# A change to a kernel

A Trainium2 kernel in Tile. Each change is traced through the code before it is run; then its result is given, and at the end why.

## The inputs

From the reference program:

~~~python
D_MODEL = 1024
BATCH = 1
SEQ = 1024
DEPTH = 1
DEC_BATCH = 8
DEC_SEQ = 4
PAST_LEN = 8192
PAGE_SIZE = 128
M_HEADS = 4
M_DK = D_MODEL // 8
M_DV = D_MODEL // 8
M_WIDTH = M_HEADS * M_DV
M_CHUNK = 128
A_HEADS = 8
A_KV_HEADS = 2
A_GROUP = A_HEADS // A_KV_HEADS
A_HEAD_DIM = 64
A_WIDTH = A_HEADS * A_HEAD_DIM
A_KV_WIDTH = A_KV_HEADS * A_HEAD_DIM
WINDOW = 128
ROT_DIM = A_HEAD_DIM // 4
ROPE_THETA = 500000.0
NORM_EPS = 1e-6
IN_SIZES = (M_HEADS * M_DK, M_HEADS * M_DK, M_WIDTH, M_HEADS, M_HEADS, M_WIDTH, M_WIDTH,
            A_WIDTH, A_KV_WIDTH, A_KV_WIDTH, A_WIDTH, D_MODEL, D_MODEL)
IN_COLS = sum(IN_SIZES)
kernel_name = 'hybrid_mlstm_swa_sink_step'
_drawn_inputs = setup_inputs
def setup_inputs(seed: int = 0) -> dict:
    key = jax.random.key(seed)
    ks = jax.random.split(key, 24)
    f32 = jnp.float32
    cw = min(WINDOW, PAST_LEN)
    nrm = lambda k, shape, s: jax.random.normal(k, shape, f32) * s
    b_f = jnp.linspace(3.0, 6.0, M_HEADS, dtype=f32)[None, :] + nrm(ks[17], (DEPTH, M_HEADS), 0.1)
    return {
        'x_prompt': nrm(ks[0], (BATCH, SEQ, D_MODEL), 1.0),
        'x_sample': nrm(ks[1], (DEC_BATCH, DEC_SEQ, D_MODEL), 1.0),
        'state_C': nrm(ks[2], (DEPTH, DEC_BATCH, M_HEADS, M_DK, M_DV), 1.0),
        'state_n': nrm(ks[3], (DEPTH, DEC_BATCH, M_HEADS, M_DK), 1.0),
        'state_m': jax.random.uniform(ks[4], (DEPTH, DEC_BATCH, M_HEADS), f32, 0.0, 2.0),
        'cache_k': nrm(ks[5], (DEPTH, DEC_BATCH, cw, A_KV_HEADS, A_HEAD_DIM), 1.0),
        'cache_v': nrm(ks[6], (DEPTH, DEC_BATCH, cw, A_KV_HEADS, A_HEAD_DIM), 1.0),
        'c_prompt': nrm(ks[7], (BATCH, D_MODEL), 1.0),
        'c_sample': nrm(ks[8], (DEC_BATCH, D_MODEL), 1.0),
        'w_ada': nrm(ks[9], (DEPTH, D_MODEL, 3 * D_MODEL), 0.5 * D_MODEL ** -0.5),
        'b_ada': nrm(ks[10], (DEPTH, 3 * D_MODEL), 0.02),
        'g_norm': 1.0 + nrm(ks[11], (DEPTH, D_MODEL), 0.02),
        'w_in': nrm(ks[12], (DEPTH, D_MODEL, IN_COLS), D_MODEL ** -0.5),
        'b_igate': nrm(ks[13], (DEPTH, M_HEADS), 0.1) - 1.0,
        'b_fgate': b_f,
        'g_mnorm': 1.0 + nrm(ks[14], (DEPTH, M_WIDTH), 0.02),
        'sinks': nrm(ks[15], (DEPTH, A_HEADS), 1.0),
        'w_m_out': nrm(ks[16], (DEPTH, M_WIDTH, D_MODEL), M_WIDTH ** -0.5),
        'w_a_out': nrm(ks[18], (DEPTH, A_WIDTH, D_MODEL), A_WIDTH ** -0.5),
        'w_out': nrm(ks[19], (DEPTH, D_MODEL, D_MODEL), D_MODEL ** -0.5),
        'g_final': 1.0 + nrm(ks[20], (D_MODEL,), 0.02),
    }
def setup_inputs(seed=0):
    import zlib
    import numpy as np
    out = dict(_drawn_inputs(seed))
    spreads = {}
    factors = {}
    for name, (base, spread) in spreads.items():
        noise = np.random.default_rng([zlib.crc32(name.encode()), seed]).standard_normal(out[name].shape)
        drawn = base * np.exp(spread * noise) if base else spread * noise
        out[name] = __import__('jax').numpy.asarray(drawn.astype(out[name].dtype))
    for name, factor in factors.items():
        out[name] = (out[name] * factor).astype(out[name].dtype)
    return out
~~~

## The kernel

This version passes the check below. Parts that the changes do not touch are left out, as marked.

~~~python
from contextlib import ExitStack
import numpy as np
import concourse.bacc as bacc
import concourse.bass as bass
import concourse.tile as tile
from concourse import mybir
from concourse.bass_utils import run_bass_kernel_spmd
F32 = mybir.dt.float32
F32R = mybir.dt.float32r
I32 = mybir.dt.int32
BF16 = mybir.dt.bfloat16
AF = mybir.ActivationFunctionType
ALU = mybir.AluOpType
AX = mybir.AxisListType
PSUM = bass.MemoryType.PSUM
DRAM = bass.MemoryType.DRAM
D = 1024
SEQ = 1024
NB = 8
NT = 4
NS = NB * NT
T = SEQ + NS
NH = 4
PAST = 8192
WIN = 128
EPS = 1e-6
NEG = -1e30
KT = D // 128
PIECES = ((0, 384), (384, 384), (768, 288))
GROUPS = ((0, 1, 2), (3, 4, 5), (6, 7))
C_ID, C_S9, C_TRI, C_CM, C_AM, C_TS, C_CS, C_RS, C_S32, C_BM = 0, 128, 137, 265, 393, 649, 681, 713, 745, 777
C_END = 785
def shape_constants():
# ... lines 34 to 41 left out
    s = np.arange(NS)
    ok = (s[:, None] // NT == s[None] // NT) & (s[:, None] <= s[None])
    c[:NS, C_TS:C_TS + NS] = ok
    c[:NS, C_CS:C_CS + NS] = np.where(ok, 0, NEG)
    c[:NH, C_RS:C_RS + NS] = np.where(s % NT == 0, NEG, 0)[None]
    for r in range(9):
        c[r::32, C_S9 + r] = 1
    for r in range(NS):
        c[r::32, C_S32 + r] = 1
    c[:NS, C_BM:C_BM + NB] = s[:, None] // NT == np.arange(NB)[None]
    inv = (f(500000.0) ** (-np.arange(0, 16, 2, dtype=f) / f(16))).astype(f)
    pos = np.concatenate([np.arange(SEQ), PAST + s % NT]).astype(f)
    ang = (pos[None, :] * inv[:, None]).astype(f)
    cs, sn = np.cos(ang).astype(f), np.sin(ang).astype(f)
# ... lines 56 to 62 left out
    r = np.arange(128)
    t = r % NT
    sm = np.full((128, 2, WIN + NS), NEG, f)
    for u in range(2):
        b = u * 4 + r // 32
        sm[:, u, :WIN] = np.where(np.arange(WIN)[None] > t[:, None], 0, NEG)
        sm[:, u, WIN:] = np.where((s[None] // NT == b[:, None]) & (s[None] % NT <= t[:, None]), 0, NEG)
    return c, rope, sm
def job_columns():
    o = np.cumsum([0, 512, 512, 512, 4, 4, 512, 512, 512, 128, 128, 512, 1024])
    mq, mk, mv, mi, mf, mo, mz, aq, ak, av, az, gm, ga = (int(v) for v in o)
    i = np.arange(128)
    pair = lambda g: (i // 64 * 4 + g) * 64 + i % 64
    cols = {("ak", 0): ak + i, ("av", 0): av + i}
    for g in range(4):
# ... lines 78 to 82 left out
    for d in range(KT):
        cols["ga", d] = ga + d * 128 + i
        cols["gm", d] = gm + d * 128 + i
    return cols, np.arange(mi, mi + 8), np.concatenate([pair(g) for g in range(4)])
JOBS = {n: i for i, n in enumerate(job_columns()[0])}
class Side:
    def __init__(self, limits):
        self.now = 0.0
        self.streams = {n: {"max": m, "gap": g, "wait": [], "live": [], "next": 0.0} for n, (m, g) in limits.items()}
    def add(self, stream, gen):
        self.streams[stream]["wait"].append(gen)
    def step(self, st, item):
        try:
            item[1] = self.now + next(item[0])
        except StopIteration:
            st["live"].remove(item)
    def tick(self):
        for st in self.streams.values():
            if st["wait"] and len(st["live"]) < st["max"] and self.now >= st["next"]:
                st["live"].append([st["wait"].pop(0), self.now])
                st["next"] = self.now + st["gap"]
            for item in list(st["live"]):
                if self.now >= item[1]:
                    self.step(st, item)
                    break
    def finish(self, *names):
        for n in names:
            st = self.streams[n]
            while st["wait"] or st["live"]:
                if not st["live"]:
                    st["live"].append([st["wait"].pop(0), self.now])
                item = st["live"][0]
                self.now = max(self.now, item[1])
                self.step(st, item)
def body(tc, a):
    nc = tc.nc
    with ExitStack() as ctx:
        cp = ctx.enter_context(tc.tile_pool(name="cp", bufs=1))
        sp = ctx.enter_context(tc.tile_pool(name="sp", bufs=1))
        ps = ctx.enter_context(tc.tile_pool(name="ps", bufs=1, space=PSUM))
        dp = ctx.enter_context(tc.tile_pool(name="dp", bufs=1, space=DRAM))
        def pg(shape, name):
            return ps.tile(shape, F32, tag="g", bufs=2, name=name)
        def pa(shape, name):
            return ps.tile(shape, F32, tag="a", bufs=2, name=name)
        def pb(shape, name):
            return ps.tile(shape, F32, tag="b", bufs=2, name=name)
        def po(shape, name):
            return ps.tile(shape, F32, tag="o", bufs=2, name=name)
        def zt(shape, name, dt=F32):
            return sp.tile(shape, dt, tag="z", bufs=20, name=name)
        def ht(shape, name, dt=F32):
            return sp.tile(shape, dt, tag="half", bufs=7, name=name)
        def sm(shape, name, bufs=3, dt=F32):
            return sp.tile(shape, dt, tag=name, bufs=bufs, name=name)
        V, S, G = nc.vector, nc.scalar, nc.gpsimd
        dma = nc.sync.dma_start
        side = Side({"m": (1, 0.0), "a": (2, 6.0), "x": (1, 0.0)})
        last_pe = [None]
        def in_order(ins):
            i = getattr(ins, "ins", ins)
            if last_pe[0] is not None:
                tc.add_manual_dep(i, last_pe[0].name, mybir.DependencyInfo(
                    mybir.DependencyClass.NoSync, mybir.DependencyReason.DATA), reason="order of the products")
            last_pe[0] = i
        def mm(out, lhsT, rhs, start, stop, share=1):
            n = int(np.prod(rhs.shape[1:]))
            side.now += max(n, 250) / 2400 if rhs.dtype == F32R else max(n * 4 // share, 128) / 2400
            in_order(nc.tensor.matmul(out, lhsT, rhs, start=start, stop=stop))
        def tr(out, in_, idn):
            side.now += 0.11
            in_order(nc.tensor.transpose(out, in_, idn))
        def recip_sqrt(v, shape, name):
            yi = sm(shape, name + "_y", 2)
            w = sm(shape, name + "_w", 2)
            V.tensor_scalar(yi.bitcast(I32), v.bitcast(I32), 1, None, op0=ALU.logical_shift_right)
            V.tensor_scalar(yi.bitcast(I32), yi.bitcast(I32), -1, 0x5F3759DF, op0=ALU.mult, op1=ALU.add)
            V.tensor_scalar(v, v, -0.5, None, op0=ALU.mult)
            for _ in range(3):
                V.tensor_tensor(w, yi, yi, op=ALU.mult)
                V.tensor_tensor(w, w, v, op=ALU.mult)
                V.scalar_tensor_tensor(yi, w, 1.5, yi, op0=ALU.add, op1=ALU.mult)
            return yi
        cst = cp.tile([128, C_END], F32, name="cst")
        dma(cst[:, :C_TRI], a["cst"][:, :C_TRI])
        ident = cst[:, C_ID:C_ID + 128]
        tri = cst[:, C_TRI:C_TRI + 128]
        cmask = cst[:, C_CM:C_CM + 128]
        amask = cst[:, C_AM:C_AM + 256]
        ones = tri[:1]
        cT = ht([128, KT, 9], "cT")
        dma(cT, a["cT"])
        vec = cp.tile([128, 36], F32, name="vec")
        dma(vec, a["vec"])
        gmn, bada, gnorm = vec[:, 0:4], vec[:, 4:28], vec[:, 28:36]
        def load_x(p):
            kn = 2 if p < 2 else 3
            ts = []
            for k in range(0, KT, kn):
                m = min(kn, KT - k)
                t = zt([128, m, PIECES[p][1]], f"x{p}_{k}")
                dma(t, a[f"xT{p}"][:, k:k + m])
                ts += [t[:, i] for i in range(m)]
            return ts
        xT = [load_x(p) for p in range(3)]
        ct = ht([128, KT, 9], "ct")
        S.activation(ct, cT, AF.Tanh, scale=0.5)
        V.scalar_tensor_tensor(ct, ct, 1.0, cT, op0=ALU.add, op1=ALU.mult)
        c32 = cp.tile([128, KT, 32], F32, name="c32")
        V.memset(c32, 0.0)
        V.tensor_scalar(c32[:, :, 0:9], ct, 0.5, None, op0=ALU.mult)
        def ada_load(chunk, name):
            raws = []
            for kk in range(KT // 2):
                raw = zt([128, 2, 512], f"adar_{name}{kk}")
                dma(raw, a["w_ada"][chunk, :, 2 * kk:2 * kk + 2])
                raws.append(raw)
            return raws
        def ada_chunk(raws, name, done):
            acc = pb([128, 512], f"ada_{name}")
            for k in range(KT):
                j = 32 * (k % 4)
                mm(acc[j:j + 32], c32[:, k], raws[k // 2][:, k % 2], start=(k < 4), stop=(k >= 4))
                yield 1.0
            mS = ht([128, 512], f"adas_{name}")
            S.copy(mS, acc)
            yield 2.5
            tp = pb([128, 4, 9], f"adat_{name}")
            for j in range(4):
                mm(tp[:, j], mS[:, j * 128:(j + 1) * 128], cst[:, C_S9:C_S9 + 9], start=True, stop=True)
            done(tp)
        A = cp.tile([128, KT, 9], F32, name="A")
        B = cp.tile([128, KT, 9], F32, name="B")
        gateT = cp.tile([128, KT, 9], F32, name="gateT")
        b1 = cp.tile([128, KT], F32, name="b1")
        V.tensor_scalar(b1, bada[:, 8:16], 1.0, None, op0=ALU.add)
        V.tensor_scalar(gmn, gmn, 0.5, None, op0=ALU.mult)
        def bc9(v, j):
            return v[:, 4 * j:4 * j + 4].unsqueeze(2).to_broadcast((128, 4, 9))
        def scale_done(j):
            def f(tp):
                o = A[:, 4 * j:4 * j + 4]
                V.tensor_tensor(o, tp, bc9(b1, j), op=ALU.add)
                V.tensor_tensor(o, o, bc9(gnorm, j), op=ALU.mult)
            return f
        def shift_done(j):
            return lambda tp: V.tensor_tensor(B[:, 4 * j:4 * j + 4], tp, bc9(bada[:, 0:8], j), op=ALU.add)
        def gate_done(j):
            return lambda tp: V.tensor_tensor(gateT[:, 4 * j:4 * j + 4], tp, bc9(bada[:, 16:24], j), op=ALU.add)
        hh = sp.tile([128, KT, T], F32R, tag="hh", bufs=1, name="hh")
        hl = sp.tile([128, KT, T], F32R, tag="hl", bufs=1, name="hl")
        one = cp.tile([128, 128], F32, name="one")
        V.memset(one, 1.0)
        def x_sq(p):
            c0, n = PIECES[p]
            acc = po([128, 384], f"xs{p}")
            for k in range(KT):
                sq = ht([128, 384], "xsq")
                S.activation(sq[:, :n], xT[p][k], AF.Square)
                j = 32 * (k % 4)
                mm(acc[j:j + 32, :n], one[:, 0:32], sq[:, :n], start=(k < 4), stop=(k >= 4))
            sums = ht([128, 384], "xsum")
            S.copy(sums[:, :n], acc[:, :n])
            return sums
        def x_rs(ps_, sums):
            blocks = [(p, i, min(128, PIECES[p][1] - i * 128)) for p in ps_ for i in range(3)]
            nb = len(blocks)
            cols = pg([128, nb], f"xc{ps_[0]}")
            for j, (p, i, m) in enumerate(blocks):
                mm(cols[:m, j:j + 1], sums[p][:, i * 128:i * 128 + m], cst[:, C_S9:C_S9 + 1], start=True, stop=True)
            ssq = cp.tile([128, nb], F32, name=f"ssq{nb}")
            if m < 128:
                V.memset(ssq[:, nb - 1:nb], 1.0)
                V.tensor_scalar(ssq[:m, nb - 1:nb], cols[:m, nb - 1:nb], 1.0 / D, EPS, op0=ALU.mult, op1=ALU.add)
            full = nb - (m < 128)
            V.tensor_scalar(ssq[:, :full], cols[:, :full], 1.0 / D, EPS, op0=ALU.mult, op1=ALU.add)
            rs = recip_sqrt(ssq, [128, nb], f"xr{nb}")
            dgs = {p: ht([128, 384], f"xdg{p}") for p in ps_}
            for j, (p, i, m) in enumerate(blocks):
                V.tensor_scalar(dgs[p][:m, i * 128:i * 128 + m], ident[:m, :m], rs[:m, j:j + 1], None, op0=ALU.mult)
            return dgs
        def x_rows(p, dg):
            rows = (pa, pa, pg)[p]([128, 384], f"xb{p}")
            for i in range(3):
                m = min(128, PIECES[p][1] - i * 128)
                c = slice(i * 128, i * 128 + m)
                mm(rows[:, c], one[:m], dg[:m, c], start=True, stop=True)
            return rows
        def x_mul(p, rows, ks):
            for k in ks:
                V.tensor_tensor(xT[p][k], xT[p][k], rows[:, :PIECES[p][1]], op=ALU.mult)
        def h_part(k, p):
            c0, n = PIECES[p]
            m = n if p < 2 else 256
            x = xT[p][k]
            S.activation(x[:, :m], x[:, :m], AF.Identity, bias=B[:, k, 0:1], scale=A[:, k, 0:1])
            if p == 2:
                xv = x[:, 256:288].rearrange("p (b t) -> p b t", t=NT)
                bb = lambda m: m[:, k, 1:9].unsqueeze(2).to_broadcast((128, NB, NT))
                V.tensor_tensor(xv, xv, bb(A), op=ALU.mult)
                V.tensor_tensor(xv, xv, bb(B), op=ALU.add)
            V.tensor_copy(hh[:, k, c0:c0 + n], x)
            V.tensor_tensor(hl[:, k, c0:c0 + n], x, hh[:, k, c0:c0 + n].bitcast(F32), op=ALU.subtract)
        def weights(src, kn, name):
            raw = sp.tile([128, kn, 128], F32, tag="wr", bufs=2, name="wr_" + name)
            dma(raw, src)
            return raw, kn, name
        def split_weights(raw, kn, name, eng):
            lo = sp.tile([128, kn, 128], F32R, tag="wl", bufs=2, name="wl_" + name)
            hi = sp.tile([128, kn, 128], F32R, tag="wh", bufs=2, name="wh_" + name)
            S.copy(hi, raw)
            eng.tensor_tensor(lo, raw, hi.bitcast(F32), op=ALU.subtract)
            return hi, lo
        banks = [pg]
        def piece(w, rh, rl, kn, name, p, evac):
            wh, wl = w
            c0, n = PIECES[p]
            banks.append(banks.pop(0))
            acc = banks[-1]([128, 384], f"g_{name}{p}")
            o = acc[:, :n]
# ... lines 303 to 309 left out
            side.tick()
        h_hi = lambda k, c0, n: hh[:, k, c0:c0 + n]
        h_lo = lambda k, c0, n: hl[:, k, c0:c0 + n]
        ready, loaded = {}, {}
        def preload(n):
            if n[0] in ("w_mo", "w_ao"):
                loaded[n] = weights(a[n[0]][n[1]], 4, f"{n[0]}{n[1]}")
            else:
                loaded[n] = weights(a["w1"][JOBS[n]], KT, f"{n[0]}{n[1]}")
        def prefetch(n, eng=V):
            if n is not None and n not in ready:
                if n not in loaded:
                    preload(n)
                ready[n] = split_weights(*loaded.pop(n), eng)
        order = []
        def job_part(n, p, evac, rh=h_hi, rl=h_lo, kn=KT):
            piece(ready[n], rh, rl, kn, f"{n[0]}{n[1]}", p, evac)
        def job(n, evac, rh=h_hi, rl=h_lo, kn=KT):
            prefetch(n)
            i = order.index(n)
            prefetch(order[i + 1] if i + 1 < len(order) else None)
            for p in range(3):
                job_part(n, p, evac, rh, rl, kn)
            del ready[n]
        def gate_load():
            w = ht([128, KT, 32], "wg")
            G.memset(w, 0.0)
            dma(w[:, :, 0:8], a["wg"])
            bias = cp.tile([128, 8], F32, name="gbias")
            dma(bias[:, 0:4], a["b_igate"].to_broadcast((128, 4)))
            dma(bias[:, 4:8], a["b_fgate"].to_broadcast((128, 4)))
            return w, bias
        def gate_piece(w, zg, p):
            c0, n = PIECES[p]
            acc = pg([128, 384], f"gg{p}")
            for k in range(KT):
                j = 32 * (k % 4)
                mm(acc[j:j + 32, :n], w[:, k], xT[p][k], start=(k < 4), stop=(k >= 4))
            S.copy(zg[:, c0:c0 + n], acc[:, :n])
        st = {}
        def gates(zg, bias):
            gp = pb([128, 9, 8], "gp")
            for c in range(9):
                n = 128 if c < 8 else NS
                mm(gp[:n, c], zg[:, c * 128:c * 128 + n], cst[:, C_S9:C_S9 + 8], start=True, stop=True)
            ig = cp.tile([128, 36], F32, name="ig")
            x = cp.tile([128, 36], F32, name="fx")
            for t, o in ((ig, 0), (x, 4)):
                V.memset(t, 0.0)
                V.tensor_tensor(t[:, 0:32].rearrange("p (h c) -> p h c", c=8),
                                gp[:, 0:8, o:o + 4].rearrange("p c h -> p h c"),
                                bias[:, o:o + 4].unsqueeze(2).to_broadcast((128, 4, 8)), op=ALU.add)
                V.tensor_tensor(t[:NS, 32:36], gp[:NS, 8, o:o + 4], bias[:NS, o:o + 4], op=ALU.add)
            e = cp.tile([128, 36], F32, name="fe")
            S.activation(e, x, AF.Abs)
            S.activation(e, e, AF.Exp, scale=-1.0)
            r = cp.tile([128, 36], F32, name="fr")
            q = cp.tile([128, 36], F32, name="fq")
            lf = cp.tile([128, 36], F32, name="lf")
# ... lines 369 to 382 left out
            an = cp.tile([128, 36], F32, name="an")
# ... lines 384 to 395 left out
            aTs = cp.tile([NH, NS], F32, name="aTs")
            bTs = cp.tile([NH, NS], F32, name="bTs")
# ... lines 398 to 407 left out
            row = cp.tile([1, 64], F32, name="row")
            V.tensor_copy(row, rp[:1, 0:64])
            am, bl = row[:, 0:32], row[:, 32:64]
            d0 = cp.tile([1, 32], F32, name="d0")
            d1 = cp.tile([1, 32], F32, name="d1")
# ... lines 413 to 418 left out
            mn = cp.tile([1, 32], F32, name="mn")
            V.tensor_tensor_scan(mn, d0, d1, 0.0, ALU.add, ALU.max)
            dma(a["m_p"], mn.rearrange("p (h c) -> p h c", c=8)[:, :, 7])
            mr = cp.tile([1, 64], F32, name="mr")
# ... lines 423 to 430 left out
            bcs = cp.tile([128, 65], F32, name="bcs")
# ... lines 432 to 436 left out
            nmd = dp.tile([32, 128], F32, name="nmd")
            wid = dp.tile([32, 128], F32, name="wid")
            dma(nmd, nm)
            dma(wid, wi)
            wend = cp.tile([128, 32], F32, name="wend")
            V.tensor_tensor(wend, an[:, 0:32], bcs[:, 0:32], op=ALU.subtract)
            S.activation(wend, wend, AF.Exp)
            dec = cp.tile([128, 32], F32, name="dec")
# ... lines 445 to 451 left out
            fl = cp.tile([128, 32], F32, name="fl")
            V.tensor_copy(fl, fp[:, 0:32])
            m0 = cp.tile([NH, NB], F32, name="m0")
            dma(m0, a["m0T"])
            cms = cp.tile([NH, NS], F32, name="cms")
# ... lines 457 to 460 left out
            sx = cp.tile([NH, 3, NS], F32, name="sx")
# ... lines 462 to 467 left out
            mle = cp.tile([NH, NS], F32, name="mle")
# ... lines 469 to 472 left out
            sxd = dp.tile([NH, 3, NS], F32, name="sxd")
            dma(sxd, sx)
            sxb = cp.tile([128, NH, 3, NS], F32, name="sxb")
# ... lines 476 to 480 left out
            fls = cp.tile([NS, 8], F32, name="fls")
            V.tensor_copy(fls, fq[:NS, 0:8])
            wes = cp.tile([NS, 4], F32, name="wes")
# ... lines 484 to 486 left out
        at = {}
        shuf = [8, 9, 10, 11, 12, 13, 14, 15, 0, 1, 2, 3, 4, 5, 6, 7] + list(range(16, 32))
        def attention_begin():
# ... lines 490 to 494 left out
            at["sink"] = cp.tile([128, 2, 4], F32, name="sink")
            dma(at["sink"], a["sinks"].to_broadcast((128, 8)).rearrange("p (k g) -> p k g", g=4))
            at["qpad"] = cp.tile([128, NB, 2, 4, NT], F32, name="qpad")
            G.memset(at["qpad"], 0.0)
            at["kTs"] = cp.tile([128, NS], F32, name="kTs")
            at["vns"] = cp.tile([NS, 128], F32, name="vns")
            at["kns"] = cp.tile([NS, 128], F32, name="kns")
        def rope(x, c0, n, dst):
            t = ht([128, 384], "ropet")[:, :n]
            V.stream_shuffle(t, x, shuf)
            V.tensor_tensor(t, t, at["sin"][:, c0:c0 + n], op=ALU.mult)
            G.tensor_tensor(x, x, at["cos"][:, c0:c0 + n], op=ALU.mult)
            m = min(n, SEQ - c0)
            V.tensor_tensor(dst[:, c0:c0 + m], x[:, :m], t[:, :m], op=ALU.add)
            return t
        half_rows = slice(0, 64), slice(64, 128)
        def ev_ak(p, acc, c0, n):
            k = ht([128, 384], "kr")[:, :n]
            S.copy(k, acc[:, :n])
            t = rope(k, c0, n, at["k"])
            if p == 2:
                V.tensor_tensor(at["kTs"], k[:, 256:288], t[:, 256:288], op=ALU.add)
        def ev_av(p, acc, c0, n):
            if p == 0:
                at["vT"] = zt([128, T], "vT")
            V.tensor_copy(at["vT"][:, c0:c0 + n], acc[:, :n])
        def kv_turn():
            kT, kTs, vT, vn, kns, vns = (at.pop(n) if n == "vT" else at[n] for n in ("k", "kTs", "vT", "vn", "kns", "vns"))
            for u in range(2):
                tp = pb([128, 4, 128], f"vtp{u}")
                for j in range(4):
                    tr(tp[:, j], vT[:, (u * 4 + j) * 128:(u * 4 + j + 1) * 128], ident)
                S.copy(vn[:, u * 4:u * 4 + 4], tp)
                yield 6.0
            tp = pb([128, 3, 128], "kvtp")
            tr(tp[:, 0], kT[:, SEQ - 128:SEQ], ident)
            tr(tp[:NS, 1], kTs, ident)
            tr(tp[:NS, 2], vT[:, SEQ:T], ident)
            kl = ht([128, 128], "kl")
            V.tensor_copy(kl, tp[:, 0])
            V.tensor_copy(kns, tp[:NS, 1])
            V.tensor_copy(vns, tp[:NS, 2])
            dma(a["k_p"], kl)
            dma(a["v_p"], vn[:, 7])
            dma(a["k_s"][0:124], a["cache_k"][4:128])
            dma(a["v_s"][0:124], a["cache_v"][4:128])
            dma(a["k_s"][124:128].rearrange("t b e -> b t e"), kns)
            dma(a["v_s"][124:128].rearrange("t b e -> b t e"), vns)
# ... lines 543 to 598 left out
            def ev_q(p, acc, c0, n):
                q = ht([128, 384], "aq")[:, :n]
                S.activation(q, acc[:, :n], AF.Copy, scale=0.125)
                t = rope(q, c0, n, qT)
                if p == 2:
                    v3 = lambda x, r: x[r, 256:288].rearrange("p (b t) -> p b t", t=NT)
                    for kv, r in enumerate(half_rows):
                        V.tensor_tensor(at["qpad"][r, :, kv, g], v3(q, r), v3(t, r), op=ALU.add)
            def ev_z(p, acc, c0, n):
                t = ht([128, 384], "zt")
                S.activation(t[:, :n], acc[:, :n], AF.Tanh, scale=0.5)
                V.scalar_tensor_tensor(s[:, c0:c0 + n], t[:, :n], 1.0, acc[:, :n], op0=ALU.add, op1=ALU.mult)
# ... lines 611 to 615 left out
        def sample_attention():
# ... lines 617 to 619 left out
            sinkr = cp.tile([128, 1], F32, name="sinkr")
# ... lines 621 to 640 left out
            mx = cp.tile([128, 2], F32, name="mxs")
# ... lines 642 to 644 left out
            nmx = cp.tile([128, 4], F32, name="nmxs")
            V.tensor_scalar(nmx[:, 0:2], mx, -1.0, None, op0=ALU.mult)
            V.tensor_scalar(nmx[:, 2:4], nmx[:, 0:2], sinkr, None, op0=ALU.add)
            den = cp.tile([128, 2], F32, name="dens")
# ... lines 649 to 675 left out
        qs = cp.tile([128, NH, NS], F32, name="qs")
        ks = cp.tile([128, NH, NS], F32, name="ks")
        vs = cp.tile([128, NH, NS], F32, name="vs")
        def factors(dot, fl_, ssq, shape, name):
            den = sm(shape, name + "den", 2)
            V.scalar_tensor_tensor(den, dot, -1.0, dot, op0=ALU.mult, op1=ALU.max)
            V.tensor_tensor(den, den, fl_, op=ALU.max)
            V.reciprocal(den, den)
            v = sm(shape, name + "v", 2)
            V.tensor_tensor(v, den, den, op=ALU.mult)
            V.tensor_tensor(v, v, ssq, op=ALU.mult)
            V.tensor_scalar(v, v, 1.0 / 128, EPS, op0=ALU.mult, op1=ALU.add)
            r = recip_sqrt(v, shape, name + "r")
            V.tensor_tensor(den, den, r, op=ALU.mult)
            return den
        def head_jobs(h):
            q = zt([128, SEQ], f"mq{h}")
            k = zt([128, SEQ], f"mk{h}")
            v = zt([128, SEQ], f"mv{h}")
            def keep(dst, smp, scale, eng):
                def ev(p, acc, c0, n):
                    m = n if p < 2 else 256
                    for o, i in ((dst[:, c0:c0 + m], acc[:, :m]),) + (((smp[:, h], acc[:, 256:288]),) if p == 2 else ()):
                        if eng == "v":
                            V.tensor_copy(o, i)
                        else:
                            S.activation(o, i, AF.Copy, scale=scale)
                return ev
# ... lines 704 to 707 left out
            def ev_o(p, acc, c0, n):
                S.activation(gt[:, c0:c0 + n], acc[:, :n], AF.Tanh, scale=0.5)
            def ev_z(p, acc, c0, n):
                t = ht([128, 384], "mzt")
                S.activation(t[:, :n], acc[:, :n], AF.Tanh, scale=0.5)
                V.scalar_tensor_tensor(t[:, :n], t[:, :n], 1.0, acc[:, :n], op0=ALU.add, op1=ALU.mult)
                go = gt[:, c0:c0 + n]
                V.scalar_tensor_tensor(go, go, 1.0, t[:, :n], op0=ALU.add, op1=ALU.mult)
# ... lines 716 to 720 left out
        def head(h, q, k, v, gt):
            an, wend, dec, fl = st["an"], st["wend"], st["dec"], st["fl"]
            C = [None]
# ... lines 724 to 752 left out
            def stage_b(p):
# ... lines 754 to 756 left out
                S_ = pa([128, 3, 128], f"S{h}_{p}")
# ... lines 758 to 792 left out
            def stage_d(p):
                cs = GROUPS[p]
                m = len(cs)
                c0, w = cs[0] * 128, m * 128
                ns = w_.pop(p)
                ty = pb([128, 3, 128], f"ty{h}_{p}")
                for i in range(m):
                    tr(ty[:, i], ns[:, i, 0:128], ident)
                V.scalar_tensor_tensor(gt[:, c0:c0 + w], ty[:, :m].rearrange("p c e -> p (c e)"), gmn[:, h:h + 1],
                                       gt[:, c0:c0 + w], op0=ALU.mult, op1=ALU.mult)
            for fn, p, lag in ((stage_a, 0, 6.0), (stage_b, 0, 6.5), (stage_c, 0, 0.5), (stage_a, 1, 9.0),
                               (stage_b, 1, 2.0), (stage_d, 0, 1.0), (stage_c, 1, 2.0), (stage_a, 2, 7.0),
                               (stage_b, 2, 2.5), (stage_d, 1, 3.0), (stage_c, 2, 11.0), (stage_d, 2, 3.0)):
                fn(p)
                yield lag
            dma(a["C_p"][h], C[0][:, 0:128])
            dma(a["n_p"][:, h:h + 1], C[0][:, 128:129])
        def sample_head(h):
# ... lines 811 to 813 left out
            vn, et = z2[:, 0:129], z2[:, 129:161]
            Cs = zt([128, NB, 129], f"Cs{h}")
            dma(Cs[:, :, 0:128], a["state_C"][h])
            dma(Cs[:, :, 128], a["state_n"][:, h])
            tk = pb([128, 2, 128], f"stk{h}")
            tr(tk[:NS, 0], ks[:, h], ident)
            tr(tk[:NS, 1], vs[:, h], ident)
            S.copy(kn[0:32], tk[:NS, 0])
            S.copy(kn[32:64], tk[:NS, 0])
# ... lines 823 to 825 left out
            S_ = pa([128, NS], f"sS{h}")
            mm(S_[:NS], ks[:, h], qs[:, h], start=True, stop=True)
            V.tensor_tensor(et, sxb[:NS, h, 0], cst[:NS, C_CS:C_CS + NS], op=ALU.add)
            S.activation(et, et, AF.Exp, bias=an[:NS, 32 + h:33 + h])
            V.tensor_tensor(et, et, S_[:NS], op=ALU.mult)
            qd = ht([128, 8, 36], "qd")
            G.memset(qd, 0.0)
            v3 = lambda t: t.rearrange("p (b t) -> p b t", t=NT)
            V.tensor_tensor(qd[:, :, 0:NT], v3(qs[:, h]), v3(sxb[:, h, 1]), op=ALU.mult)
            qf = qd.rearrange("p b r -> p (b r)")
            wm = sm([NS, NB], "wm", 2)
            V.tensor_scalar(wm, cst[:NS, C_BM:C_BM + NB], wes[:, h:h + 1], None, op0=ALU.mult)
            vf = zt([NS, NB, 129], f"vf{h}")
            V.tensor_tensor(vf, vn.unsqueeze(1).to_broadcast((NS, NB, 129)),
                            wm.unsqueeze(2).to_broadcast((NS, NB, 129)), op=ALU.mult)
            vm = zt([96, NB, 129], f"vm{h}", F32R)
            S.copy(vm[0:32], vf)
            V.tensor_tensor(vm[32:64], vf, vm[0:32].bitcast(F32), op=ALU.subtract)
            V.tensor_copy(vm[64:96], vf)
            yield 9.0
            num = po([128, 129], f"sn{h}")
            for b in range(NB):
                j = b % 4 * 32
                mm(num[j:j + 32], qf[:, b * NS:(b + 1) * NS], Cs[:, b], start=(b < 4), stop=(b >= 4 and j > 0))
            mm(num[:NS], et, vn, start=False, stop=True)
            ns4 = ht([128, 129], "sns4")
            S.copy(ns4, num)
            G.tensor_tensor(Cs, Cs, sxb[:, h, 2, 0:NB].unsqueeze(2).to_broadcast((128, NB, 129)), op=ALU.mult)
            yield 0.0
            Cf, vmf = Cs.rearrange("p b e -> p (b e)"), vm.rearrange("p b e -> p (b e)")
            for b0 in range(0, 1032, 344):
                up = pa([128, 344], f"sU{h}_{b0}")
                mm(up, kn, vmf[:, b0:b0 + 344], start=True, stop=True)
                V.tensor_tensor(Cf[:, b0:b0 + 344], Cf[:, b0:b0 + 344], up, op=ALU.add)
                yield 3.0
            dma(a["C_s"][h], Cs[:, :, 0:128])
            dma(a["n_s"][:, h], Cs[:, :, 128])
            tot = po([128, 129], f"st{h}")
            mm(tot[:NS], cst[:, C_S32:C_S32 + NS], ns4, start=True, stop=True)
            ns = ht([NS, 129], "sns")
            S.copy(ns, tot[:NS])
# ... lines 867 to 870 left out
            V.tensor_scalar(ns[:, 0:128], ns[:, 0:128], f, None, op0=ALU.mult)
            yield 13.0
            ty = pb([128, NS], f"sty{h}")
            tr(ty, ns[:, 0:128], ident[:NS, :NS])
            ys = ym[h][:, SEQ:T]
            V.scalar_tensor_tensor(ys, ty, gmn[:, h:h + 1], ys, op0=ALU.mult, op1=ALU.mult)
        def split(y, name):
            his, los = [], []
            for k in range(4):
                hi = zt([128, T], f"{name}h{k}", F32R)
                lo = zt([128, T], f"{name}l{k}", F32R)
                S.copy(hi, y[k])
                V.tensor_tensor(lo, y[k], hi.bitcast(F32), op=ALU.subtract)
                his.append(hi)
                los.append(lo)
                y[k] = None
            return his, los
        u = [None] * KT
        ts = {}
        def gate_job(gname, d):
            ts[gname, d] = tt = []
            def ev(p, acc, c0, n):
                t = ht([128, 384], f"{gname}t{d}_{p}")
                S.activation(t[:, :n], acc[:, :n], AF.Tanh, scale=0.5)
                tt.append(t)
            job((gname, d), ev)
        def att_out(d, y):
            u[d] = zt([128, T], f"u{d}")
            tt = ts.pop(("ga", d))
            job(("w_ao", d), lambda p, acc, c0, n: V.scalar_tensor_tensor(
                u[d][:, c0:c0 + n], tt[p][:, :n], 1.0, acc[:, :n], op0=ALU.add, op1=ALU.mult),
                lambda k, c0, n: y[0][k][:, c0:c0 + n], lambda k, c0, n: y[1][k][:, c0:c0 + n], 4)
        def mem_out(d, y):
            tt = ts.pop(("gm", d))
            def ev(p, acc, c0, n):
                t, us = tt[p][:, :n], u[d][:, c0:c0 + n]
                V.scalar_tensor_tensor(t, t, 1.0, acc[:, :n], op0=ALU.add, op1=ALU.mult)
                (G if d > 5 else V).tensor_tensor(us, us, t, op=ALU.add)
            job(("w_mo", d), ev, lambda k, c0, n: y[0][k][:, c0:c0 + n], lambda k, c0, n: y[1][k][:, c0:c0 + n], 4)
        order += [("ak", 0), ("av", 0)]
        for h in range(NH):
            order += [(n, h) for n in ("aq", "az", "mq", "mk", "mv", "mo", "mz")]
        for gn, wn in (("ga", "w_ao"), ("gm", "w_mo")):
            for d in range(KT - 2):
                order += [(gn, d), (wn, d)]
            order += [(gn, KT - 2), (gn, KT - 1), (wn, KT - 2), (wn, KT - 1)]
        def run(gen):
            for _ in gen:
                pass
        steps = lambda g, n: [next(g, None) for _ in range(n)]
        def pair(ks, p, accs):
            c0, n = PIECES[p]
            for k in ks:
                for job_, acc in zip(order[:2], accs):
                    wh, wl = ready[job_]
                    o = acc[:, :n]
                    mm(o, wh[:, k], h_hi(k, c0, n), start=(k == 0), stop=False)
                    mm(o, wh[:, k], h_lo(k, c0, n), start=False, stop=False)
                    mm(o, wl[:, k], h_hi(k, c0, n), start=False, stop=(k == KT - 1))
        def pair_end(p, accs):
            c0, n = PIECES[p]
            ev_ak(p, accs[0], c0, n)
            ev_av(p, accs[1], c0, n)
        half = range(4), range(4, KT)
        sc0 = ada_chunk(ada_load(2, "sc0"), "sc0", scale_done(0))
        sh0 = ada_chunk(ada_load(0, "sh0"), "sh0", shift_done(0))
        preload(order[0])
        preload(order[1])
        sc1 = ada_chunk(ada_load(3, "sc1"), "sc1", scale_done(1))
        sh1 = ada_chunk(ada_load(1, "sh1"), "sh1", shift_done(1))
        sums = {0: x_sq(0)}
        dgs = x_rs((0,), sums)
        sums[1] = x_sq(1)
        rows = {0: x_rows(0, dgs[0])}
        x_mul(0, rows[0], range(KT))
        sums[2] = x_sq(2)
        dgs.update(x_rs((1, 2), sums))
        steps(sc0, 9)
        for p in (1, 2):
            rows[p] = x_rows(p, dgs[p])
        x_mul(1, rows[1], half[0])
        run(sc0)
        x_mul(2, rows[2], half[0])
        prefetch(order[0], G)
        run(sh0)
        acc = [(pg([128, 384], "g_ak0"), pg([128, 384], "g_av0")),
               (po([128, 384], "g_ak1"), pa([128, 384], "g_av1")),
               (pa([128, 384], "g_ak2"), po([128, 384], "g_av2"))]
        for k in half[0]:
            h_part(k, 0)
            if k == 0:
                prefetch(order[1])
        pair(half[0], 0, acc[0])
        for k in half[0]:
            h_part(k, 1)
        x_mul(1, rows[1], half[1])
        steps(sc1, 9)
        pair(half[0], 1, acc[1])
        for k in half[0]:
            h_part(k, 2)
        run(sc1)
        steps(sh1, 9)
        x_mul(2, rows[2], half[1])
        pair((0, 1), 2, acc[2])
        run(sh1)
        pair((2, 3), 2, acc[2])
        attention_begin()
        wg, gbias = gate_load()
        preload(order[2])
        dma(cst[:, C_TRI:], a["cst"][:, C_TRI:])
        for p in range(3):
            for k in half[1]:
                h_part(k, p)
            if p == 1:
                prefetch(order[2])
            if p:
                pair_end(p - 1, acc[p - 1])
            pair(half[1], p, acc[p])
        pair_end(2, acc[2])
        zg = zt([128, T], "zg")
        for p in range(3):
            gate_piece(wg, zg, p)
        side.add("m", gates(zg, gbias))
        side.add("a", kv_turn())
        gbs = []
        def gate_rows():
            gbs.append(zt([128, D], "gbc", F32))
            gbs.append(zt([128, D], "gsb", F32))
            for k in range(KT):
                lp = ht([128, 160], "glp")
                V.tensor_copy(lp[:, 0:128], gateT[:, k, 0:1].to_broadcast((128, 128)))
                V.tensor_copy(lp[:, 128:160].rearrange("p (b t) -> p b t", t=NT),
                              gateT[:, k, 1:9].unsqueeze(2).to_broadcast((128, NB, NT)))
                yield 8.0
                gp = pb([128, 256], f"gbp{k}")
                mm(gp[:, 0:128], lp[:, 0:128], ident, start=True, stop=True)
                mm(gp[:NS, 128:256], lp[:, 128:160], ident, start=True, stop=True)
                S.activation(gbs[0][:, k * 128:(k + 1) * 128], gp[:, 0:128], AF.Copy, scale=0.25)
                S.activation(gbs[1][:NS, k * 128:(k + 1) * 128], gp[:NS, 128:256], AF.Copy, scale=0.25)
                yield 6.0
        def ada_gate():
            for j in range(2):
                raws = ada_load(4 + j, f"ga{j}")
                yield 10.5
                yield from ada_chunk(raws, f"ga{j}", gate_done(j))
        for h in range(NH):
            if h == 1:
                side.add("x", ada_gate())
            queries(h)
            if h == NH - 1:
                side.add("a", sample_attention())
            head_jobs(h)
        yax = ymx = None
        for n, d in order[2 + 7 * NH:2 + 7 * NH + 2 * KT]:
            if n == "ga":
                gate_job("ga", d)
            else:
                if d == 0:
                    side.finish("a", "x")
                    yax = split(ya, "ya")
                att_out(d, yax)
        rest = order[2 + 7 * NH + 2 * KT:]
        for n, d in rest[:-2]:
            if n == "gm":
                gate_job("gm", d)
            else:
# ... lines 1037 to 1043 left out
        side.finish("x")
        gbc, gsb = gbs
        for n in rest[-2:]:
            prefetch(n)
        wo_h = sp.tile([128, KT, D], F32R, tag="hh", bufs=1, name="wo_h")
        wo_l = sp.tile([128, KT, D], F32R, tag="hl", bufs=1, name="wo_l")
        for k in range(KT):
            raw = zt([128, D], f"wo{k}") if k % 2 else sp.tile([128, D], F32, tag="wr", bufs=2, name=f"wo{k}")
# ... lines 1052 to 1054 left out
        for n, d in rest[-2:]:
            mem_out(d, ymx)
        gf = zt([128, D], "gf", F32)
        dma(gf, a["g_final"].to_broadcast((128, D)))
        def residual(tb, n):
            xb = zt([128, D], f"xr{tb}", F32)
            dma(xb[:n], a["x_prompt"][tb * 128:tb * 128 + 128] if tb < 8 else a["x_sample"])
            return xb
        def add_part(xb, src, gb, n, cf, ss):
            t = ht([128, 512], "fot")[:n, :cf.stop - cf.start]
            V.tensor_tensor(t, src, gb[:n, cf], op=ALU.mult)
            V.tensor_tensor(xb[:n, cf], xb[:n, cf], t, op=ALU.add)
            jk = ht([128, 512], "fjk", BF16)
            S.activation(jk[:n, :cf.stop - cf.start], xb[:n, cf], AF.Square, accum_out=ss)
        def last_norm(tb, xb, n, ss, parts):
# ... lines 1070 to 1075 left out
            yo = a["y_p"][tb * 128:tb * 128 + 128] if tb < 8 else a["y_s"]
            lo, hi = slice(0, 512), slice(512, D)
            if tb == 7:
                V.tensor_tensor(xb[:n, lo], xb[:n, lo], gf[:n, lo], op=ALU.mult)
                S.activation(xb[:n, lo], xb[:n, lo], AF.Copy, scale=r)
            else:
                V.scalar_tensor_tensor(xb[:n, lo], xb[:n, lo], r, gf[:n, lo], op0=ALU.mult, op1=ALU.mult)
# ... lines 1083 to 1085 left out
        def sample_rows():
            xb = residual(8, NS)
            acc = [po([128, 512], f"fo8_{f}") for f in range(2)]
            for kq in range(0, KT, 4):
                raws = []
                for k in range(kq, kq + 4):
                    raws.append(zt([128, D], f"wos{k}"))
                    dma(raws[-1], a["w_out"][k * 128:(k + 1) * 128])
                yield
                for f in range(2):
                    for j in range(4):
                        mm(acc[f][32 * j:32 * j + 32], u[kq + j][:, SEQ:T], raws[j][:, f * 512:f * 512 + 512],
                           start=(kq == 0), stop=(kq > 0))
            ss = sm([128, 3], "fss", 2)
            for f in range(2):
                t = ht([128, 512], "fo8s")[:NS]
                S.copy(t, acc[f][0:32])
                for j in (32, 64, 96):
                    V.tensor_tensor(t, acc[f][j:j + 32], t, op=ALU.add)
                add_part(xb, t, gsb, NS, slice(f * 512, f * 512 + 512), ss[:NS, f:f + 1])
            last_norm(8, xb, NS, ss, (0, 1))
        rows8 = sample_rows()
        for tb in range(8):
# ... lines 1109 to 1112 left out
            uh = sp.tile([128, KT, 128], F32R, tag="wh", bufs=2, name=f"uh{tb}")
            ul = sp.tile([128, KT, 128], F32R, tag="wl", bufs=2, name=f"ul{tb}")
# ... lines 1115 to 1120 left out
            for f, (p0, pn) in enumerate(parts):
                cf = slice(p0, p0 + pn)
                acc = pg([128, 512], f"fo{tb}_{f}")
                o = acc[:, :pn]
                for k in range(KT):
                    mm(o, uh[:, k], wo_h[:, k, cf], start=(k == 0), stop=False)
                    mm(o, uh[:, k], wo_l[:, k, cf], start=False, stop=False)
                    mm(o, ul[:, k], wo_h[:, k, cf], start=False, stop=(k == KT - 1))
                add_part(xb, o, gbc, 128, cf, ss[:, f:f + 1])
            last_norm(tb, xb, 128, ss, parts)
OUTS = {
    "y_p": (SEQ, D), "y_s": (NS, D), "C_p": (NH, 128, 128), "n_p": (128, NH), "m_p": (1, NH),
    "k_p": (128, 128), "v_p": (128, 128), "C_s": (NH, 128, NB, 128), "n_s": (128, NH, NB), "m_s": (NH, NB),
    "k_s": (128, NB, 128), "v_s": (128, NB, 128),
}
def lay_out(i):
    f = np.ascontiguousarray
    cols, gcols, arows = job_columns()
    w = np.asarray(i["w_in"])[0]
    tiles = lambda m, kn: m.reshape(kn, 128, -1, 128).transpose(2, 1, 0, 3)
    cst, rope, smask = shape_constants()
    c = np.concatenate([np.asarray(i["c_prompt"]), np.asarray(i["c_sample"])])
    sinks = np.asarray(i["sinks"])[0]
    r = np.arange(128)
    x = np.concatenate([np.asarray(i["x_prompt"])[0], np.asarray(i["x_sample"]).reshape(NS, D)])
    xt = x.T.reshape(8, 128, T).transpose(1, 0, 2)
    d = {
        "xT0": xt[:, :, 0:384], "xT1": xt[:, :, 384:768], "xT2": xt[:, :, 768:T],
        "cst": cst, "rope": rope, "smask": smask,
        "vec": np.concatenate([np.asarray(i["g_mnorm"])[0].reshape(4, 128).T,
                               np.asarray(i["b_ada"])[0].reshape(24, 128).T,
                               np.asarray(i["g_norm"])[0].reshape(8, 128).T], 1),
        "cT": c.T.reshape(8, 128, 9).transpose(1, 0, 2),
        "x_prompt": np.asarray(i["x_prompt"])[0], "x_sample": np.asarray(i["x_sample"]).reshape(NS, D),
        "w_ada": np.asarray(i["w_ada"])[0].reshape(8, 128, 6, 512).transpose(2, 1, 0, 3),
        "w1": tiles(w[:, np.concatenate(list(cols.values()))], 8),
        "wg": w[:, gcols].reshape(8, 128, 8).transpose(1, 0, 2),
        "w_ao": tiles(np.asarray(i["w_a_out"])[0][arows], 4),
        "w_mo": tiles(np.asarray(i["w_m_out"])[0], 4),
        "w_out": np.asarray(i["w_out"])[0],
        "b_igate": np.asarray(i["b_igate"]), "b_fgate": np.asarray(i["b_fgate"]),
        "sinks": np.asarray(i["sinks"]), "sink_rows": sinks[r % 32 // 4][:, None],
        "g_final": np.asarray(i["g_final"])[None],
        "m0T": np.asarray(i["state_m"])[0].T,
        "state_C": np.asarray(i["state_C"])[0].transpose(1, 2, 0, 3),
        "state_n": np.asarray(i["state_n"])[0].transpose(2, 1, 0),
        "cache_k": np.asarray(i["cache_k"])[0].reshape(NB, 128, 128).transpose(1, 0, 2),
        "cache_v": np.asarray(i["cache_v"])[0].reshape(NB, 128, 128).transpose(1, 0, 2),
    }
    return {k: f(v) for k, v in d.items()}
def build(d):
    nc = bacc.Bacc("TRN2", target_bir_lowering=False, num_devices=1)
    aps = {}
    for k, v in d.items():
        aps[k] = nc.dram_tensor(k, v.shape, mybir.dt.from_np(v.dtype), kind="ExternalInput").ap()
    for k, s in OUTS.items():
        aps[k] = nc.dram_tensor(k, s, F32, kind="ExternalOutput").ap()
    with tile.TileContext(nc) as tc:
        body(tc, aps)
    return nc
def unpack(r):
    kv = lambda t: np.ascontiguousarray(t.transpose(1, 0, 2)).reshape(1, NB, 128, 2, 64)
    f = np.ascontiguousarray
    return (
        r["y_p"].reshape(1, SEQ, D), r["y_s"].reshape(NB, NT, D),
        r["C_p"].reshape(1, 1, NH, 128, 128), f(r["n_p"].T).reshape(1, 1, NH, 128), r["m_p"].reshape(1, 1, NH),
        r["k_p"].reshape(1, 1, 128, 2, 64), r["v_p"].reshape(1, 1, 128, 2, 64),
        f(r["C_s"].transpose(2, 0, 1, 3))[None], f(r["n_s"].transpose(2, 1, 0))[None], f(r["m_s"].T)[None],
        kv(r["k_s"]), kv(r["v_s"]),
    )
def kernel(**inputs):
    d = lay_out(inputs)
    nc = build(d)
    r = run_bass_kernel_spmd(nc, [d], core_ids=[0])
    return unpack(r.results[0])
~~~

## The check

Each version is built for the chip and then run in the instruction-level simulator with its race detector on. The run must end, and the outputs must be finite and agree with the reference within bounds. A version can fail by a data race, a semaphore race, a deadlock, NaN or inf, wrong values, a read of memory that it has not written, or a refusal by the build. The simulator fills memory that was never written with NaN and refuses most reads of bytes that still belong to an earlier tile. Tile gives a tile its slot at its first write; tiles of one tag take their slots in the order in which the code first writes them, while other ready work may be reordered; a deadlock over slots is found when the kernel is built. The race detector takes semaphore waits and drains, with what follows from them, as order. Queue order serves between TensorE's matmuls and transposes, except in the row-tile case below; on another engine it does not order a compute instruction's write after an earlier compute instruction's read, whatever the distance. It also counts as data races, when nothing orders them, two engines on one PSUM bank and 32-partition quadrant, reads included; two matmuls from different row tiles of one tiling mode into one bank and quadrant; and two Pool instructions in which different Q7 cores both read or both write the same 16 partitions, the cores being counted from each operand's start partition. A wait on an engine's compute instruction covers its earlier compute instructions. Most reads of SBUF or PSUM bytes last written under another tensor's name are refused, padding included.

## Change 1, to the kernel above

~~~diff
--- before.py
+++ after.py
@@ -172,9 +172,9 @@
         ones = tri[:1]
         cT = ht([128, KT, 9], "cT")
         dma(cT, a["cT"])
-        vec = cp.tile([128, 36], F32, name="vec")
+        vec = cp.tile([128, 28], F32, name="vec")
         dma(vec, a["vec"])
-        gmn, bada, gnorm = vec[:, 0:4], vec[:, 4:28], vec[:, 28:36]
+        gmn, bada, gnorm = vec[:, 0:4], vec[:, 4:20], vec[:, 20:28]
         def load_x(p):
             kn = 2 if p < 2 else 3
             ts = []
@@ -198,22 +198,24 @@
                 dma(raw, a["w_ada"][chunk, :, 2 * kk:2 * kk + 2])
                 raws.append(raw)
             return raws
-        def ada_chunk(raws, name, done):
+        def ada_rows(raws, name, mS):
             acc = pb([128, 512], f"ada_{name}")
-            for k in range(KT):
-                j = 32 * (k % 4)
-                mm(acc[j:j + 32], c32[:, k], raws[k // 2][:, k % 2], start=(k < 4), stop=(k >= 4))
-                yield 1.0
-            mS = ht([128, 512], f"adas_{name}")
+            for k0 in (0, 4):
+                for k in range(k0, k0 + 4):
+                    j = 32 * (k % 4)
+                    mm(acc[j:j + 32], c32[:, k], raws[k // 2][:, k % 2], start=(k < 4), stop=(k >= 4), share=4)
+                yield 2.0
             S.copy(mS, acc)
             yield 2.5
+        def ada_chunk(raws, name, done):
+            mS = ht([128, 512], f"adas_{name}")
+            yield from ada_rows(raws, name, mS)
             tp = pb([128, 4, 9], f"adat_{name}")
             for j in range(4):
                 mm(tp[:, j], mS[:, j * 128:(j + 1) * 128], cst[:, C_S9:C_S9 + 9], start=True, stop=True)
             done(tp)
         A = cp.tile([128, KT, 9], F32, name="A")
         B = cp.tile([128, KT, 9], F32, name="B")
-        gateT = cp.tile([128, KT, 9], F32, name="gateT")
         b1 = cp.tile([128, KT], F32, name="b1")
         V.tensor_scalar(b1, bada[:, 8:16], 1.0, None, op0=ALU.add)
         V.tensor_scalar(gmn, gmn, 0.5, None, op0=ALU.mult)
@@ -227,8 +229,6 @@
             return f
         def shift_done(j):
             return lambda tp: V.tensor_tensor(B[:, 4 * j:4 * j + 4], tp, bc9(bada[:, 0:8], j), op=ALU.add)
-        def gate_done(j):
-            return lambda tp: V.tensor_tensor(gateT[:, 4 * j:4 * j + 4], tp, bc9(bada[:, 16:24], j), op=ALU.add)
         hh = sp.tile([128, KT, T], F32R, tag="hh", bufs=1, name="hh")
         hl = sp.tile([128, KT, T], F32R, tag="hl", bufs=1, name="hl")
         one = cp.tile([128, 128], F32, name="one")
@@ -945,7 +945,7 @@
         x_mul(0, rows[0], range(KT))
         sums[2] = x_sq(2)
         dgs.update(x_rs((1, 2), sums))
-        steps(sc0, 9)
+        steps(sc0, 3)
         for p in (1, 2):
             rows[p] = x_rows(p, dgs[p])
         x_mul(1, rows[1], half[0])
@@ -964,12 +964,12 @@
         for k in half[0]:
             h_part(k, 1)
         x_mul(1, rows[1], half[1])
-        steps(sc1, 9)
+        steps(sc1, 3)
         pair(half[0], 1, acc[1])
         for k in half[0]:
             h_part(k, 2)
         run(sc1)
-        steps(sh1, 9)
+        steps(sh1, 3)
         x_mul(2, rows[2], half[1])
         pair((0, 1), 2, acc[2])
         run(sh1)
@@ -992,27 +992,33 @@
             gate_piece(wg, zg, p)
         side.add("m", gates(zg, gbias))
         side.add("a", kv_turn())
-        gbs = []
+        gbs, gate_sums = [], []
         def gate_rows():
-            gbs.append(zt([128, D], "gbc", F32))
-            gbs.append(zt([128, D], "gsb", F32))
-            for k in range(KT):
-                lp = ht([128, 160], "glp")
-                V.tensor_copy(lp[:, 0:128], gateT[:, k, 0:1].to_broadcast((128, 128)))
-                V.tensor_copy(lp[:, 128:160].rearrange("p (b t) -> p b t", t=NT),
-                              gateT[:, k, 1:9].unsqueeze(2).to_broadcast((128, NB, NT)))
-                yield 8.0
-                gp = pb([128, 256], f"gbp{k}")
-                mm(gp[:, 0:128], lp[:, 0:128], ident, start=True, stop=True)
-                mm(gp[:NS, 128:256], lp[:, 128:160], ident, start=True, stop=True)
-                S.activation(gbs[0][:, k * 128:(k + 1) * 128], gp[:, 0:128], AF.Copy, scale=0.25)
-                S.activation(gbs[1][:NS, k * 128:(k + 1) * 128], gp[:NS, 128:256], AF.Copy, scale=0.25)
-                yield 6.0
+            pick = cp.tile([128, 160], F32, name="pick")
+            s9 = cst[:, C_S9:C_S9 + 9]
+            V.tensor_copy(pick[:, 0:128], s9[:, 0:1].to_broadcast((128, 128)))
+            V.tensor_copy(pick[:, 128:160].rearrange("p (b t) -> p b t", t=NT),
+                          s9[:, 1:9].unsqueeze(2).to_broadcast((128, NB, NT)))
+            for name, n, c in (("gbc", 128, slice(0, 128)), ("gsb", NS, slice(128, 160))):
+                gb = zt([128, D], name, F32)
+                gbs.append(gb)
+                dma(gb[:n], a["b_gate"].to_broadcast((n, D)))
+                V.tensor_scalar(gb[:n], gb[:n], 0.25, None, op0=ALU.mult)
+                yield 4.0
+                for j in range(2):
+                    o = gb[:n, j * 512:(j + 1) * 512]
+                    gp = pb([128, 512], f"{name}{j}")
+                    mm(gp[:n], pick[:, c], gate_sums[j], start=True, stop=True)
+                    V.scalar_tensor_tensor(o, gp[:n], 0.25, o, op0=ALU.mult, op1=ALU.add)
+                    yield 4.0
         def ada_gate():
             for j in range(2):
                 raws = ada_load(4 + j, f"ga{j}")
+                if j == 0:
+                    both = zt([128, 2, 512], "gsums")
+                    gate_sums.extend(both[:, i] for i in range(2))
                 yield 10.5
-                yield from ada_chunk(raws, f"ga{j}", gate_done(j))
+                yield from ada_rows(raws, f"ga{j}", gate_sums[j])
         for h in range(NH):
             if h == 1:
                 side.add("x", ada_gate())
@@ -1148,10 +1154,11 @@
         "xT0": xt[:, :, 0:384], "xT1": xt[:, :, 384:768], "xT2": xt[:, :, 768:T],
         "cst": cst, "rope": rope, "smask": smask,
         "vec": np.concatenate([np.asarray(i["g_mnorm"])[0].reshape(4, 128).T,
-                               np.asarray(i["b_ada"])[0].reshape(24, 128).T,
+                               np.asarray(i["b_ada"])[0, :2 * D].reshape(16, 128).T,
                                np.asarray(i["g_norm"])[0].reshape(8, 128).T], 1),
         "cT": c.T.reshape(8, 128, 9).transpose(1, 0, 2),
         "x_prompt": np.asarray(i["x_prompt"])[0], "x_sample": np.asarray(i["x_sample"]).reshape(NS, D),
+        "b_gate": np.asarray(i["b_ada"])[:, 2 * D:],
         "w_ada": np.asarray(i["w_ada"])[0].reshape(8, 128, 6, 512).transpose(2, 1, 0, 3),
         "w1": tiles(w[:, np.concatenate(list(cols.values()))], 8),
         "wg": w[:, gcols].reshape(8, 128, 8).transpose(1, 0, 2),
~~~

### Trace

1. The diff, hunk by hunk.
   - `vec` shrinks from 36 to 28 columns; `bada` becomes 16 columns and `gnorm` moves to 20:28.
   - `ada_chunk` is split. `ada_rows` has one pb bank, two groups of four products with `share=4`, two 2.0 yields, a copy into the caller's `mS`, then a 2.5 yield. `mS` stays a "half" tile in `ada_chunk`.
   - `gateT` and `gate_done` go.
   - `steps(sc0, 9)`, `steps(sc1, 9)` and `steps(sh1, 9)` become 3.
   - `gate_rows` is rewritten: `pick` in cp, `gbc` and `gsb` in tag z loaded with `b_gate`, and one pb bank per half.
   - `ada_gate` gains `both = zt([128, 2, 512], "gsums")` in tag z and copies its row sums there.
   - `lay_out` cuts the bias in `vec` and adds "b_gate".

2. `vec` shapes: 4 + 16 + 8 = 28, and `np.asarray(i["b_ada"])[0, :2 * D].reshape(16, 128).T` gives 16 columns. `bada[:, 0:8]` serves shift and `bada[:, 8:16]` serves scale. The only reader of 16:24 was `gate_done`, which is removed. These indices agree.

3. Step counts: the old generator yielded eight times 1.0 and then 2.5, so 9 steps ended after the `S.copy`. The new one yields 2.0 after k=0..3, 2.0 after k=4..7, and 2.5 after the copy, so 3 steps stop at the same place. `run(sc0)` then emits the turn and `done(tp)`. `share` alters only `side.now`, so it moves interleaving and no operand.

4. PSUM flags in `ada_rows`: k=0..3 start at rows 0, 32, 64 and 96, with `start=True` each. The Trainium skill's PSUM page says a first matmul clears the bits of the bank in the quadrants it writes, so four quadrants stay independent. k=4..7 accumulate onto them. All products use K=128, hence no differing row tiles.

5. Arithmetic of the gate: `c[r::32, C_S9 + r] = 1` makes column r sum rows r, r+32, r+64 and r+96. `pick[:, 0:128]` repeats column 0, and `pick[:, 128:160]` repeats columns 1..8 four times each. So `mm(gp[:n], pick[:, c], gate_sums[j], ...)` yields condition row 0 on 128 rows, or row 1+b on sample rows. Output is 512 fp32, one bank. The result 0.25·gp + 0.25·bias equals the former 0.25·(sum+bias). `c32` holds nine live columns and zeros elsewhere, and each quadrant is fully written.

6. Is everything written before it is read? `dma(gb[:n], ...)` fills 128 or 32 rows before the scaling. `both[:, 0]` and `both[:, 1]` are each filled by `S.copy(mS, acc)` over 128 rows. `side.finish("a", "x")` at the first `w_ao` has emitted all of `ada_gate` before the att_out products. `gate_rows` is named in no printed `side.add`; the call must lie in the left-out lines 1037 to 1043, inside the second loop, since `gbc, gsb = gbs` follows. On legality: V reads one PSUM input, and S writes SBUF. Both engines may do that.

7. Space: cp loses 288 bytes of `gateT` and 32 of `vec`, and gains 640 for `pick`, so growth is 320 bytes. Tag z keeps its slot size ([128, T] is 4224 bytes, `both` 4096). The growth is small, so no sum is formed.

8. Slots of z, with `bufs=20`. The new tile's life: `both` is first written in the first `ada_rows` of `ada_gate`, which starts at h == 1 and is finished at the latest at `w_ao` 0. It is last read by the products of `gate_rows`, in the second loop. It therefore holds one slot throughout the first loop. What else is live there?
   - `split(ya, "ya")` makes 4 `hi` and 4 `lo` tiles: 8, read by every `att_out` up to d=7.
   - The four `ym[h]` are read by the second split, after the loop. Their allocation is in left-out `head_jobs`. They are [128, T] (`ym[h][:, SEQ:T]`), 16,896 bytes in all. The printed pools already take z 84,480, hh and hl 67,584, wr, wl and wh 24,576, half 14,336: 190,976 of about 212,992, leaving about 22,000 for cst and the rest. So z is by far the likeliest home.
   - `u[d] = zt([128, T], ...)`: one more per d, all kept to the end.

9. Trips: at d=0 the count is 8 + 4 + 1 = 13, plus 1 for `both`, 14. At d=4 it is 17 + 1 = 18. At d=6, 19 + 1 = 20. At d=7, 20 + 1 = 21. The kernel above needed exactly 20, the pool size; now the first write of `u[7]` finds no free slot.

10. Can a slot come free while `u[7]` waits? The eight `yax` tiles are released only after piece 2 of job ("w_ao", 7). `ym` is released by the second split, whose z tiles are first written after `u[7]`. `both` is released by `gate_rows`, whose own `gbc` and `gsb` are z tiles written later too. So only piece 2 of the same job could help.

11. Does piece 2 depend on the write of `u[7]`? `banks = [pg]` is the only printed setting, and tag "g" has two buffers. Piece 0 takes one, piece 1 the other, and piece 2 needs piece 0's bank back. That bank is freed by the evacuation `V.scalar_tensor_tensor(u[d][:, c0:c0 + n], ...)`, which is the first write of `u[7]`. The ring is closed: `u[7]` waits for `yax`, `yax` for piece 2, piece 2 for the bank, the bank for `u[7]`. A wider `banks` before this point would break it. The rotation hints at one being added somewhere, but the first loop is printed in full and adds none; the "m" stream, which uses pa and po, is finished in no printed line before the second loop.

12. Remaining places: tag "half" loses the `lp` tiles and the gate's `mS`, so its pressure falls. Tag "b" is used by short-lived tiles, each read soon after it is filled; no hold across generators was added there.

13. Forecast: the arithmetic, shapes and order of the new gate path hold. What decides is the z slot that `gsums` holds from `ada_gate` to `gate_rows`: 21 live tiles for 20 slots at `u[7]`, with the accumulator banks of tag "g" closing a cycle. The build should find that deadlock. Doubt remains only over the left-out home of `ym` and any unseen change to `banks`.

Verdict before the run: it deadlocks (chance of passing: 22 in 100).

### Result

The version deadlocked.

~~~text
DeadlockException: Deadlock detected!
Tile wh_w_mo0_6774 (needed by I-6775, InstTensorCopy from kernel.py::293) is waiting for a slot of tag 'wh' of pool 'sp' (bufs=2); all of that tag's slots are held by wh_gm0_6726, wh_w_ao7_6677.
Tile u7_6722 (needed by I-6742, InstTensorScalarPtr from kernel.py::900) is waiting for a slot of tag 'z' of pool 'sp' (bufs=20); all of that tag's slots are held by gsums_1754, mg0_1530, mg1_2730, mg2_3860, mg3_5079, u0_5473, u1_5760, u2_5949, u3_6136, u4_6311, u5_6450, u6_6673, yah0_5457, yah1_5461, yah2_5465, yah3_5469, yal0_5458, yal1_5462, yal2_5466, yal3_5470.
Tile wr_w_mo1_6925 (needed by I-6926, InstDMACopy from kernel.py::288) is waiting for a slot of tag 'wr' of pool 'sp' (bufs=2); all of that tag's slots are held by wr_gm1_6874, wr_w_mo0_6771.
Tile g_w_ao72_6757 (needed by I-6758, InstMatmult from kernel.py::151) is waiting for a slot of tag 'g' of pool 'ps' (bufs=2); all of that tag's slots are held by g_w_ao70_6729, g_w_ao71_6743.
If the tiles on a line above must be live at the same time, raise bufs= for their tag or give some of them another tag.
  line 1200, in kernel: nc = build(d)
  line 1185, in build: with tile.TileContext(nc) as tc:
~~~

## Trying a fix

Steps 9 to 11 found it: `u7` needs a slot of tag 'z' (bufs=20), held by `gsums`, four `mg`, seven `u` and eight `ya` tiles; `g_w_ao72` closes the ring. The sums need a home outside z between `ada_gate` and `gate_rows`; DRAM costs no SBUF.

~~~diff
--- before.py
+++ after.py
@@ -993,5 +993,6 @@
         side.add("m", gates(zg, gbias))
         side.add("a", kv_turn())
-        gbs, gate_sums = [], []
+        gbs = []
+        gsd = dp.tile([128, 2, 512], F32, name="gsd")
         def gate_rows():
             pick = cp.tile([128, 160], F32, name="pick")
@@ -1009,5 +1010,7 @@
                     o = gb[:n, j * 512:(j + 1) * 512]
                     gp = pb([128, 512], f"{name}{j}")
-                    mm(gp[:n], pick[:, c], gate_sums[j], start=True, stop=True)
+                    gs = ht([128, 512], "gsr")
+                    dma(gs, gsd[:, j])
+                    mm(gp[:n], pick[:, c], gs, start=True, stop=True)
                     V.scalar_tensor_tensor(o, gp[:n], 0.25, o, op0=ALU.mult, op1=ALU.add)
                     yield 4.0
@@ -1015,9 +1018,8 @@
             for j in range(2):
                 raws = ada_load(4 + j, f"ga{j}")
-                if j == 0:
-                    both = zt([128, 2, 512], "gsums")
-                    gate_sums.extend(both[:, i] for i in range(2))
                 yield 10.5
-                yield from ada_rows(raws, f"ga{j}", gate_sums[j])
+                mS = ht([128, 512], f"adas_ga{j}")
+                yield from ada_rows(raws, f"ga{j}", mS)
+                dma(gsd[:, j], mS)
         for h in range(NH):
             if h == 1:
~~~

At `u7` tag z falls from 21 tiles to 20, as in the kernel above. Each half of the sums borrows a "half" tile as the old `mS` did, and the reload takes one where `lp` stood, for no longer: at most six gate tiles plus one, within 7. Tile orders the reload after the store. The DRAM round trip copies whole 128 by 512 blocks. What remains is the 320 bytes in cp and the left-out placement of `gate_rows`. Chance of passing: 86 in 100.

The patched version passed the check.

The run confirms that with the sums out of tag z the build finishes and the check passes; the patched version was not run on a chip. It cures the fault and keeps the new gate path. It gives up keeping the sums in SBUF: two stores and four reloads are added.

## Why change 1 failed

The deciding rule is the slot count read from the code: a slot of a tag stays taken until the last use of its tile, so a write beyond `bufs` waits, and it waits for ever when no holder can be released before that write has run. Before the change `gateT` lay in `cp` and each `mS` was a short-lived half tile, so the last `u` tile just fitted.

On a chip. The build stops while the instructions are being ordered, so no program exists and nothing reaches a chip.

The trace in hindsight. The forecast was right, and by the real cause. Steps 8 to 11 decided it, and they hold.

Step 8 placed `ym` in tag z by inference, as `head_jobs` is partly left out; the message shows four `mg` tiles there, likely those. Step 11 left open whether `banks` grows earlier; the message names tag g for the third piece of ("w_ao", 7), with both slots held by the first two, which fits a list that had not grown. Step 6 inferred where `gate_rows` is added; neither result shows that place.

The patched version passed with `pick` still in `cp`, so the growth of 320 bytes in step 7 fits.

To carry over. When a change adds a tile to a shared tag and keeps it across a loop, count every live tile of that tag against `bufs` at the trip that has the most, here the last. Then check whether every holder's release depends on the write that waits, for instance through an accumulator bank which that write frees.
